# A change to a kernel

A Trainium2 kernel in raw Bass. Each change is traced through the code before it is run; then its result is given, and at the end why.

## The inputs

From the reference program:

~~~python
D_MODEL = 1024
BATCH = 1
SEQ = 256
DEPTH = 1
CHUNK = 64
CONV_A_GROUPS = 8
CONV_A_GROUP_DIM = D_MODEL // 16
CONV_A_DIM = CONV_A_GROUPS * CONV_A_GROUP_DIM
CONV_A_WIDTH = 3
DN_HEADS = 4
DN_HEAD_DIM = D_MODEL // 8
DN_DIM = DN_HEADS * DN_HEAD_DIM
DN_CONV_WIDTH = 4
MIX_DIM = CONV_A_DIM + DN_DIM
IN_PROJ_DIM = 3 * CONV_A_DIM + 4 * DN_DIM + 2 * DN_HEADS
N_GROUPS = 4
EXPERTS_PER_GROUP = 8
N_EXPERTS = N_GROUPS * EXPERTS_PER_GROUP
TOP_K = 2
EXPERT_FF = D_MODEL // 2
MOE_BLOCK = 128
EPS = 1e-6
DEPTH_2 = 2
N_EVEN = (DEPTH_2 + 1) // 2
N_ODD = DEPTH_2 // 2
RET_HEADS = 4
RET_DV = D_MODEL // 2 // RET_HEADS
RET_DK = RET_DV
ROPE_BASE = 10000.0
GLA_HEADS = 4
GLA_DV = D_MODEL // 2 // GLA_HEADS
GLA_DK = GLA_DV // 2
GLA_RANK = 16
GLA_TAU = 16.0
AB_IN = sum(AB_SIZES)
HGRN_DK = 128
HGRN_HEADS = D_MODEL // HGRN_DK
HGRN_DV = D_MODEL // HGRN_HEADS
C_IN = 4 * D_MODEL
D_FF = ((8 * D_MODEL // 3 + 255) // 256) * 256
N_EXPERTS_2 = 8
_drawn_inputs = setup_inputs
def setup_inputs(seed=0):
    out = dict(first_inputs(seed))
    for name, value in second_inputs(seed + 1).items():
        if name != "x":
            out[name + "_2"] = value
    return out
def setup_inputs(seed=0):
    import zlib
    import numpy as np
    out = dict(_drawn_inputs(seed))
    spreads = {}
    factors = {'norm_mix_g_2': 2.91,
     'norm_ffn_g_2': 9.13,
     'final_norm_g_2': 8.076,
     'gla_b_a2_2': 4.074,
     'ret_norm_g_2': 22.853,
     'gla_norm_g_2': 8.0,
     'hgrn_lb_logits_2': 8.0,
     'hgrn_norm_g_2': 30.417}
    for name, (base, spread) in spreads.items():
        noise = np.random.default_rng([zlib.crc32(name.encode()), seed]).standard_normal(out[name].shape)
        drawn = base * np.exp(spread * noise) if base else spread * noise
        out[name] = __import__('jax').numpy.asarray(drawn.astype(out[name].dtype))
    for name, factor in factors.items():
        out[name] = (out[name] * factor).astype(out[name].dtype)
    return out
~~~

## The kernel

This version passes the check below. Parts that the changes do not touch are left out, as marked.

~~~python
from contextlib import ExitStack
import concourse.bass as bass
from concourse import mybir
import numpy as np
F32 = mybir.dt.float32
F32R = mybir.dt.float32r
I32 = mybir.dt.int32
ALU = mybir.AluOpType
ACT = mybir.ActivationFunctionType
AX_X = mybir.AxisListType.X
EXP_LN = "natural_log_exp_and_others"
P = 128
T = 256
NT = T // P
D = 1024
KC = D // P
# ... lines 17 to 20 left out
PIECE = 4096
SLOTS = 7
DENSE_SLOTS = 5
# ... lines 24 to 27 left out
C_EYE, C_GROUP, C_CAUSAL, C_BEFORE, C_IOTA, C_ROT = (n * P for n in range(6))
# ... lines 29 to 36 left out
CONSTS = C_SMALL_END
# ... lines 38 to 60 left out
        both = p // (2 * s) == f // (2 * s)
# ... lines 62 to 72 left out
class Steps:
    def __init__(self, sem, label, known, found):
        self.sem, self.label, self.known, self.found, self.n = sem, label, known, found, 0
# ... lines 76 to 79 left out
        assert (self.label, what) not in self.found, (self.label, what)
        self.found[self.label, what] = self.n
    def at(self, what):
        return self.sem, self.known[self.label, what] if self.known else 1
    def last(self, back=0):
        return self.sem, self.n - back
def program(nc, known, A):
    found = {}
    ctx = ExitStack()
    with ctx:
        def sb(name, shape, dt=F32):
            return ctx.enter_context(nc.sbuf_tensor(name, shape, dt))
        def sem(name):
            return ctx.enter_context(nc.semaphore(name))
        def steps(label):
            return Steps(sem(label), label, known, found)
# ... lines 96 to 100 left out
        ring, ring_r = two_views("ring", [P, SLOTS, PIECE], [PIECE] * SLOTS)
        xT = sb("xT", [P, KC, T])
        hT = sb("hT", [P, KC, T])
        consts = sb("consts", [P, CONSTS])
# ... lines 105 to 111 left out
        psum = ctx.enter_context(nc.psum_tensor("psum", [P, 8, 512], F32))
        eye = consts[:, C_EYE:C_EYE + P]
        group_ones = consts[:, C_GROUP:C_GROUP + P]
        causal = consts[:, C_CAUSAL:C_CAUSAL + P]
        before = consts[:, C_BEFORE:C_BEFORE + P]
# ... lines 117 to 123 left out
        def carve_r(at, n):
            part = 0
            while at >= ARENA_CUTS[part]:
                at -= ARENA_CUTS[part]
                part += 1
            assert at + n <= ARENA_CUTS[part]
            return arena_r[part][:, at:at + n]
        def bank(b, n=1):
            return psum[:, b:b + n, :].rearrange("p b c -> p (b c)")
# ... lines 133 to 140 left out
        loaded_small = sem("loaded_small")
        loaded_consts = sem("loaded_consts")
        loaded_x = sem("loaded_x")
        landed = {part: [sem(f"{part}_landed_{s}") for s in range(SLOTS)]
                  for part in ("one", "moe1", "two", "moe2")}
        loaded_positions = sem("loaded_positions")
        out_written = sem("out_written")
        stages = ("mix1", "route1", "mix2", "ffn", "hgrn", "route2", "final")
        V = {s: steps(f"{s}_vector") for s in stages}
        S = {s: steps(f"{s}_scalar") for s in stages}
        E = {s: steps(f"{s}_tensor") for s in stages}
        G = {s: steps(f"{s}_pool") for s in stages}
        moe_sems = {}
        for m in ("moe1", "moe2"):
            moe_sems[m] = {w: sem(f"{m}_{w}") for w in (
# ... lines 156 to 163 stand in the diff
            return w[r0:r0 + k * P, :].rearrange("(k p) n -> p k n", p=P), k, D
        w_in, w_out = A["w_in"][0], A["w_out"][0]
        ab_in, ab_out = A["ab_w_in_2"][0], A["ab_w_out_2"][0]
        c_in, c_out = A["c_w_in_2"][0], A["c_w_out_2"][0]
        ffn_g, ffn_u, ffn_d = A["ffn_w_gate_2"][0], A["ffn_w_up_2"][0], A["ffn_w_down_2"][0]
        FF = ffn_g.shape[1]
        FFC = FF // 256
        ONE = [("q", cols(w_in, 1536)), ("k", cols(w_in, 2048)), ("v", cols(w_in, 2560)),
# ... lines 172 to 181 left out
        for half in range(2):
# ... lines 183 to 186 left out
        def piece(part, name):
            n = order[part].index(name)
            before_ = [order[part][m] for m in range(n % DENSE_SLOTS, n + 1, DENSE_SLOTS)]
            slot = slot_of(part, name)
            return (ring[:, slot, :], landed[part][slot],
                    sum(32 if x.startswith("ffn_gu") else 16 for x in before_))
        def slot_of(part, name):
            return order[part].index(name) % DENSE_SLOTS
        def last_in(part, slot):
            return [name for name in order[part] if slot_of(part, name) == slot][-1]
        def piece_used(name):
            stage = ("mix1" if name in order["one"] else "ffn" if name.startswith("ffn") else
                     "hgrn" if name[0] == "h" or name.startswith("out3") else "mix2")
            return E[stage].at(f"{name}_1")
# ... lines 201 to 208 stand in the diff
        for u in range(1, UNITS):
            MOE2_ORDER += [("g", u), ("u", u), ("d", u - 1)]
        MOE2_ORDER += [("d", UNITS - 1)]
        NP2 = len(MOE2_ORDER)
        TURNS2 = NP2 // SLOTS
        assert NP2 % SLOTS == 0
        tail_at = HC * 10
# ... lines 216 to 218 left out
        def _(sp):
            sp.dma_start(xT[:, :, :], A["xT"]).then_inc(loaded_x, 16)
            sp.dma_start(small[:, :], A["small"]).then_inc(loaded_small, 16)
            def send(view, slot, landed_sem):
                src, k, n = view
                sp.dma_start(ring[:, slot, 0:k * n].rearrange("p (k n) -> p k n", n=n), src)\
                    .then_inc(landed_sem, 16)
            def send_part(part, pieces, wait_before=None, after_first=None):
                for n, (name, view) in enumerate(pieces):
                    if n == DENSE_SLOTS and after_first:
                        after_first()
                    if part == "one" and n == 1:
                        sp.dma_start(consts[:, :], A["consts"]).then_inc(loaded_consts, 16)
                    slot = slot_of(part, name)
                    if n >= DENSE_SLOTS:
                        sp.wait_ge(*piece_used(pieces[n - DENSE_SLOTS][0]))
                    elif wait_before is not None:
                        wait_before(slot)
                    if name.startswith("ffn_gu"):
                        for half, (src, k, w) in enumerate(view):
                            sp.dma_start(ring[:, slot, :].rearrange("p (k a n) -> p k a n", a=2, n=256)[:, :, half, :],
                                         src).then_inc(landed[part][slot], 16)
# ... lines 241 to 246 left out
            for s in (0, 1, 4, 5, 2, 3):
                sp.wait_ge(*piece_used(last_in("one", s) if s < DENSE_SLOTS else "z"))
                w, k, n = ((wg1, KC, FF1), (wu1, KC, FF1), (wd1, 4, D))[s // 2]
                send((w[s % 2].rearrange("(p k) n -> p k n", p=P), k, n), s, landed["moe1"][s])
            sp.wait_ge(*V["route1"].at("trips"))
            trips1 = sp.value_load(trips[0:1, 0:1], min_val=PAIRS, max_val=PAIRS * PASSES1)
            pair_reg = sp.alloc_register("pair")
            with sp.Fori(1, trips1) as i:
                sp.reg_alu(pair_reg, i, PAIRS - 1, op=ALU.bitwise_and)
                pair = sp.snap(pair_reg, min_val=0, max_val=PAIRS - 1)
                expert = [sp.snap(pair * 2 + x, min_val=x, max_val=NE1 - 2 + x) for x in range(2)]
                for s in range(6):
                    sp.wait_ge(moe_sems["moe1"]["up_done" if s < 4 else "down_done"], i + 1)
                    send(moe1_piece(expert[s % 2], s), s, landed["moe1"][s])
            def after_moe1(slot):
                if slot < 6:
                    sp.wait_ge(moe_sems["moe1"]["up_done" if slot < 4 else "down_done"], trips1 + 1)
            def positions():
                sp.wait_ge(moe_sems["moe1"]["spread_added"], trips1 * 4 + 5)
                sp.dma_start(a_pos, A["positions"]).then_inc(loaded_positions, 16)
            send_part("two", TWO, after_moe1, positions)
# ... lines 268 to 281 stand in the diff
                if m < SLOTS:
                    sp.wait_ge(*piece_used(last_in("two", slot) if slot < DENSE_SLOTS else "hg1"))
                else:
                    sp.wait_ge(*moe2_used(0, m))
                send(moe2_piece(0, m), slot, landed["moe2"][slot])
            sp.wait_ge(*V["route2"].at("trips"))
            trips2 = sp.value_load(trips[0:1, 1:2], min_val=NE2, max_val=NE2 * PASSES2)
            expert_reg = sp.alloc_register("expert")
            with sp.Fori(1, trips2) as i:
                sp.reg_alu(expert_reg, i, NE2 - 1, op=ALU.bitwise_and)
                e = sp.snap(expert_reg, min_val=0, max_val=NE2 - 1)
# ... lines 293 to 300 stand in the diff
                sp.dma_start(A["out"][:, ks, :], hT[:, ks, :]).then_inc(out_written, 16)
            sp.wait_ge(out_written, 32)
        SQ = carve(0, KC * T)
        RSTD = carve(KC * T, T)
        def norm_scalar(act, st, tag, waits):
            s = S[st]
            for half in range(2):
# ... lines 308 to 314 left out
            nc.scalar.activation(RSTD, bank(7)[:, 0:T], ACT.Ln, bias=eps_col, scale=1.0 / D).then_inc(*s.step())
# ... lines 316 to 340 left out
        def three(out, a, b, start, stop, **kw):
            (ah, al), (bh, bl) = a, b
            nc.tensor.matmul(out, ah, bh, start=start, stop=False, **kw)
            nc.tensor.matmul(out, ah, bl, start=False, stop=False, **kw)
            return nc.tensor.matmul(out, al, bh, start=False, stop=stop, **kw)
        tok = [ring_r[TOKENS][:, n * KC * T:(n + 1) * KC * T].rearrange("p (k t) -> p k t", t=T) for n in range(2)]
        w_hi = ring_r[HIS][:, :].rearrange("p (k n) -> p k n", n=512)
        def tokens_hi(act, st, tag="h"):
            for half in range(2):
                act.wait_ge(*V[st].at(tag if half else f"{tag}_first"))
                ks = slice(4 * half, 4 * half + 4)
                nc.scalar.activation(tok[0][:, ks, :], hT[:, ks, :], ACT.Copy).then_inc(*S[st].step())
# ... lines 353 to 364 left out
        def weights_hi_of(act, st, part, name, quarters, before=None):
# ... lines 366 to 368 left out
            for q in quarters:
# ... lines 370 to 372 left out
                nc.scalar.activation(w_hi[:, :, c], w[:, :, c], ACT.Copy).then_inc(*S[st].step())
                S[st].name(f"{name}_hi{q}")
        def weights_lo_of(pool, st, part, name, quarters=range(4)):
            w = ring[:, slot_of(part, name), :].rearrange("p (k n) -> p k n", n=512)
            lo = ring_r[slot_of(part, name)][:, :].rearrange("p (k n) -> p k n", n=512)
# ... lines 378 to 383 left out
        def project(pe, st, part, name, free, quarters=range(4)):
            lo = ring_r[slot_of(part, name)][:, :].rearrange("p (k n) -> p k n", n=512)
# ... lines 386 to 404 left out
        def project_rows(pe, st, part, name, free, quarters=range(4)):
            lo = ring_r[slot_of(part, name)][:, :].rearrange("p (k n) -> p k n", n=512)
# ... lines 407 to 786 left out
        def mixer1_vector(dve):
# ... lines 788 to 923 left out
            for n in range(1, len(LEVELS)):
                last = n == len(LEVELS) - 1
                for half in range(2):
# ... lines 927 to 931 left out
                    nc.vector.tensor_tensor(m1_Y[:, c], m1_Y[:, c], bank(half), ALU.subtract).then_inc(*v.step())
# ... lines 933 to 937 left out
            for c in range(NCH):
                t, off = c // 2, (c % 2) * CH
                if c:
                    dve.wait_ge(*e.at(f"vp{c}"))
                    u = per_head(m1_u)[off:off + CH, :, t * P:(t + 1) * P]
                    nc.vector.tensor_tensor(u, u, bank(4)[off:off + CH, :].rearrange("p (h n) -> p h n", n=P),
                                            ALU.subtract).then_inc(*v.step())
                    v.name(f"vn{c}")
                if c < NCH - 1:
# ... lines 947 to 949 left out
                    for h in range(H4):
# ... lines 951 to 953 left out
                        else:
                            nc.vector.scalar_tensor_tensor(m1_S[c % 2][:, hs], m1_S[(c - 1) % 2][:, hs],
                                                           m1_g[:, 100 + 4 * h + c:101 + 4 * h + c], bank(5)[:, hs],
                                                           ALU.mult, ALU.add).then_inc(*v.step())
# ... lines 958 to 975 left out
        r_hrow = carve(2400, NT * D)
        r_base = 2400 + NT * D
        o_Xg, o_silu, o_hid, o_hidT, o_y = (r_base, r_base + 1024, r_base + 1536, r_base + 2048, r_base + 2560)
        x_Xg, x_silu, x_hid, x_hidT, x_y = (carve(o_Xg, 1024), carve(o_silu, 512), carve(o_hid, 512),
                                            carve(o_hidT, 512), carve(o_y, 1024))
        r_base += 3584
        x_pick, x_share, x_shareT = (carve(r_base + 256 * n, 256) for n in range(3))
        r_base += 768
        r_base += 560
        r_work = carve(r_base, 1024)
        HALF = PIECE // 2
        class Moe:
            def __init__(self, name, st, part, per, slots, experts, units, groups, gain, router, cell, tables):
# ... lines 989 to 995 stand in the diff
                self.slot, self.gate = (carve(tables + n * NT * self.width, NT * self.width)
                                        .rearrange("p (t c) -> p t c", t=NT) for n in range(2))
            def by_pass(self, table):
                at = slice(self.per, self.per + self.passes * self.experts)
                return table[:, :, at].rearrange("p t (s n) -> p t s n", s=self.passes)
            def trip_count(self, eng):
                return eng.value_load(self.cell, min_val=self.iters, max_val=self.iters * self.passes)
            def banks(self, u):
                return (0, 1) if u % 2 == 0 else (4, 5)
        M1 = Moe("moe1", "route1", "moe1", 2, C1, NE1, 1, 4, param("ffn_g", 8), param("router1", 288), 0,
                 r_base + 1024)
        M2 = Moe("moe2", "route2", "moe2", 1, C2, NE2, UNITS, 0, param("ffn2_g", 8, 8), param("router2", 64), 1,
                 r_base - 560)
# ... lines 1009 to 1036 left out
        def route_scalar(act, m, waits):
# ... lines 1038 to 1041 left out
            for t in range(NT):
                for half in range(2):
                    act.wait_ge(*e.at(f"hrow{t}{half}"))
                    row = r_hrow[:, t * D:(t + 1) * D]
                    if m.groups:
                        nc.scalar.activation(row.rearrange("p (k b c) -> p k b c", k=KC, b=KC)[:, :, 4 * half:4 * half + 4, :],
                                             bank(2 * t + half).rearrange("p (b c k) -> p k b c", b=4, k=KC),
                                             ACT.Copy).then_inc(*s.step())
                    else:
                        nc.scalar.activation(row[:, half * 512:half * 512 + 512], bank(2 * t + half),
                                             ACT.Copy).then_inc(*s.step())
# ... lines 1053 to 1061 left out
        def route_vector(dve, m):
# ... lines 1063 to 1069 left out
            def do(ins):
                ins.then_inc(*v.step())
# ... lines 1072 to 1155 left out
        def moe_tensor(pe, m):
            sem_, per, C = m.sem, m.per, m.slots
            s, v = S[m.st], V[m.st]
            def gather(i):
                pe.wait_ge(sem_["pick_ready"], i + 2)
                pe.wait_ge(sem_["gathered_kept"], i + 1)
                for k in range(KC):
                    for t in range(NT):
                        mm = nc.tensor.matmul(bank(7)[:, k * PC:(k + 1) * PC],
                                              r_hrow[:, t * D + k * P:t * D + (k + 1) * P],
                                              x_pick[:, t * PC:(t + 1) * PC], start=(t == 0), stop=(t == NT - 1))
                mm.then_inc(sem_["gathered"], 1)
# ... lines 1168 to 1172 left out
                pe.wait_ge(sem_["gathered_kept"], i + 2)
                pe.wait_ge(sem_["hidden_done"], i + 1)
# ... lines 1175 to 1180 left out
                mm.then_inc(sem_["up_done"], 1)
            def share_transposed(i):
                pe.wait_ge(sem_["share_ready"], i + 2)
                pe.wait_ge(sem_["spread_added"], i * 4 + 1)
# ... lines 1185 to 1188 left out
                pe.wait_ge(sem_["y_kept"], i + 1)
                pe.wait_ge(sem_["shareT_kept"], i + 2)
                for r in range(4):
                    if r >= 2:
                        pe.wait_ge(sem_["spread_added"], i * 4 + r)
# ... lines 1194 to 1197 left out
                    mm.then_inc(sem_["spread_done"], 1)
            def down(i):
                pe.wait_ge(sem_["hidden_done"], i + 2)
                pe.wait_ge(sem_["hiddenT_kept"], i + 1)
# ... lines 1202 to 1205 left out
                pe.wait_ge(sem_["y_kept"], i + 1)
                pe.wait_ge(sem_["hiddenT_kept"], i + 2)
# ... lines 1208 to 1214 left out
                mm.then_inc(sem_["down_done"], 1)
# ... lines 1216 to 1231 left out
        def moe_scalar(act, m):
            sem_ = m.sem
            v = V[m.st]
            def silu(i):
                act.wait_ge(sem_["up_done"], i + 2)
                act.wait_ge(sem_["hidden_done"], i + 1)
                nc.scalar.activation(q_silu.rearrange("p (f c) -> p f c", f=4),
                                     bank(0)[0:PC, :].rearrange("p (c f) -> p f c", f=4), ACT.Silu)\
                    .then_inc(sem_["silu_done"], 1)
            def keep_share(i):
                act.wait_ge(sem_["shareT_done"], i + 2)
                act.wait_ge(sem_["spread_done"], i * 4 + 1)
                nc.scalar.activation(q_shareT, bank(4)[0:PC, 0:T], ACT.Copy).then_inc(sem_["shareT_kept"], 1)
            def keep_gathered(i):
                act.wait_ge(sem_["gathered"], i + 2)
                nc.scalar.activation(q_Xg, bank(7), ACT.Copy).then_inc(sem_["gathered_kept"], 1)
            def keep_hidden(i):
                act.wait_ge(sem_["hiddenT_done"], i + 2)
                act.wait_ge(sem_["down_done"], i + 1)
                nc.scalar.activation(q_hidT.rearrange("p (f c) -> p f c", f=4),
                                     bank(6).rearrange("p (f c) -> p f c", f=4)[:, :, 0:PC], ACT.Copy)\
                    .then_inc(sem_["hiddenT_kept"], 1)
            for w in ("silu_done", "shareT_kept", "gathered_kept", "hiddenT_kept", "y_kept"):
                act.sem_inc(sem_[w], 1)
# ... lines 1256 to 1258 left out
            with act.Fori(0, n) as i:
# ... lines 1260 to 1263 left out
                act.wait_ge(sem_["down_done"], i + 2)
                act.wait_ge(sem_["spread_done"], i * 4 + 5)
                nc.scalar.activation(q_y[:, 0:512], bank(2)[0:PC, :], ACT.Copy)
                nc.scalar.activation(q_y[:, 512:1024], bank(2)[PC:2 * PC, :], ACT.Copy).then_inc(sem_["y_kept"], 1)
            keep_share(n)
            return n
        def moe_vector(dve, m):
            sem_, per, C = m.sem, m.per, m.slots
            def pick(i):
                for t in range(NT):
                    for x in range(per):
                        ins = nc.vector.tensor_scalar(pick_block(x_pick, t, x), consts[:, C_IOTA:C_IOTA + C],
                                                      m.slot[:, t, bass.ds(i * per + (per + x), 1)], None, ALU.is_equal)
                ins.then_inc(sem_["pick_ready"], 1)
            def share(i):
                for t in range(NT):
                    for x in range(per):
                        col = bass.ds(i * per + x, 1)
                        ins = nc.vector.tensor_scalar(pick_block(x_share, t, x, P), consts[:, C_IOTA:C_IOTA + C],
                                                      m.slot[:, t, col], m.gate[:, t, col], ALU.is_equal, ALU.mult)
                ins.then_inc(sem_["share_ready"], 1)
            def hidden(i):
                dve.wait_ge(sem_["silu_done"], i + 2)
                dve.wait_ge(sem_["hiddenT_done"], i + 1)
                nc.vector.tensor_tensor(q_hid.rearrange("p (f c) -> p f c", f=4),
                                        q_silu.rearrange("p (f c) -> p f c", f=4),
                                        bank(0)[PC:2 * PC, :].rearrange("p (c f) -> p f c", f=4), ALU.mult)\
                    .then_inc(sem_["hidden_done"], 1)
            def add_spread(i):
                for r in range(4):
                    dve.wait_ge(sem_["spread_done"], i * 4 + r + 2)
                    x = xT[:, 2 * r:2 * r + 2, :]
                    nc.vector.tensor_tensor(x, x, bank(5 - r % 2).rearrange("p (b t) -> p b t", t=T), ALU.add)\
                        .then_inc(sem_["spread_added"], 1)
            for w in ("pick_ready", "share_ready", "hidden_done", "spread_added"):
                dve.sem_inc(sem_[w], 1)
            pick(0)
            nc.vector.memset(x_share, 0.0)
            nc.vector.memset(x_hid, 0.0)
            nc.vector.memset(q_y, 0.0).then_inc(sem_["start"], 1)
            dve.wait_ge(sem_["start"], 1)
            n = m.trip_count(dve)
            with dve.Fori(0, n) as i:
                dve.wait_ge(sem_["shareT_done"], i + 1)
                share(i)
                dve.wait_ge(sem_["gathered"], i + 2)
                pick(i + 1)
                add_spread(i)
                hidden(i)
            dve.wait_ge(sem_["shareT_done"], n + 1)
            share(n)
# ... lines 1315 to 1516 stand in the diff
            def hidden(i, u):
# ... lines 1518 to 1565 stand in the diff
        c_S = [carve(HC * 7, 512), carve(HC * 7 + 512, 512)]
        y_cat = carve(HC * 8, KC * T)
        c_small = carve(HC * 20, 128)
        c_decay = c_small[:, 0:16]
        c_retk = c_small[:, 16:24]
        c_lb, c_omlb = c_small[:, 24:32], c_small[:, 32:40]
        NL = len(LEVELS)
# ... lines 1573 to 1615 left out
        def gated_difference(dve, x, n):
# ... lines 1617 to 1621 left out
            nc.vector.tensor_tensor(x.w[n % 2].rearrange("p (b i) -> p b i", i=2 * size), g,
                                    g[:, :, size - 1:size].to_broadcast([P, x.N // (2 * size), 2 * size]),
                                    ALU.subtract).then_inc(*v.step())
            v.name(f"{x.tag}d{n}")
        def scaled_queries(dve, x, w, scale=1.0):
            v = V[x.st]
            if x.padded:
                for par in range(2):
                    ins = nc.vector.scalar_tensor_tensor(
# ... lines 1631 to 1917 left out
        def mixer2_pool(pool):
            def lo(name, quarters=range(4)):
# ... lines 1920 to 2022 left out
        F_HI = 4
        def ffn_unit(n):
# ... lines 2025 to 2028 left out
            hi = carve_r(f_hi_at + (n % F_HI) * HALF, HALF)
# ... lines 2030 to 2038 left out
        def ffn_tensor(pe):
# ... lines 2040 to 2042 left out
            def gate_or_up(n, a, c):
                _, lo, hi, _, name = ffn_unit(n)
# ... lines 2045 to 2053 left out
            def down(n, c):
                _, lo, hi, _, name = ffn_unit(n)
# ... lines 2056 to 2079 left out
        def ffn_scalar(act):
            st = "ffn"
            e, s, v = E[st], S[st], V[st]
            def split(n):
                src, _, hi, landed_at, _ = ffn_unit(n)
                act.wait_ge(*landed_at)
                if n >= F_HI:
                    act.wait_ge(*e.at(ffn_unit(n - F_HI)[4]))
                nc.scalar.activation(hi, src, ACT.Copy).then_inc(*s.step())
                s.name(f"w_hi{n}")
# ... lines 2090 to 2112 left out
        def ffn_weights_lo(dve, n):
            src, lo, hi, _, _ = ffn_unit(n)
# ... lines 2115 to 2153 left out
        for half in range(2):
# ... lines 2155 to 2232 left out
        def hgrn_pool(pool):
            def lo(name, quarters=range(4)):
# ... lines 2235 to 2357 left out
            final_scalar(act, [(moe_sems["moe2"]["spread_added"], n * 4 + x) for x in (3, 5)])
# ... lines 2359 to 2415 left out
    core = {"target_bir_lowering": False, "num_devices": 1, "dynamic_dma_scratch_size": 1024}
# ... lines 2417 to 2422 left out
~~~

## The check

Each version is built for the chip and then run in the instruction-level simulator with its race detector on. The run must end, and the outputs must be finite and agree with the reference within bounds. A version can fail by a data race, a semaphore race, a deadlock, NaN or inf, wrong values, a read of memory that it has not written, or a refusal by the build. The simulator fills memory that was never written with NaN and refuses most reads of bytes that still belong to an earlier tile.

## Change 1, to the kernel above

~~~diff
--- before.py
+++ after.py
@@ -156,8 +156,9 @@
                 "gate_done", "up_done", "silu_done", "hidden_done", "hiddenT_done", "hiddenT_kept",
                 "down_done", "y_kept", "shareT_done", "shareT_kept", "spread_done", "spread_added",
                 "gathered", "gathered_kept", "pick_ready", "share_ready", "start")}
-        gathered_lo, hiddenT_lo = sem("moe2_gathered_lo"), sem("moe2_hiddenT_lo")
-        weights_hi, weights_lo = sem("moe2_weights_hi"), sem("moe2_weights_lo")
+        more_done = sem("moe2_more_done")
+        for w in ("silu_more_done", "y_more_kept"):
+            moe_sems["moe2"][w] = sem(f"moe2_{w}")
         def cols(w, c0, n=512):
             return w[:, c0:c0 + n].rearrange("(k p) n -> p k n", p=P), KC, n
         def rows(w, r0, k):
@@ -201,8 +202,8 @@
         NE1, NE2, FF1, FF2 = 32, 8, 512, 3584
         PAIRS = NE1 // 2
         UNITS = FF2 // 512
-        C1, C2 = 32, 128
-        PASSES1, PASSES2 = T // C1, T // C2
+        C1, C2 = 32, 96
+        PASSES1, PASSES2 = T // C1, -(-T // C2)
         wg1, wu1, wd1 = A["w_gate"][0], A["w_up"][0], A["w_down"][0]
         wg2, wu2, wd2 = A["moe_w_gate_2"][0], A["moe_w_up_2"][0], A["moe_w_down_2"][0]
         MOE2_ORDER = [("g", 0), ("u", 0)]
@@ -268,14 +269,15 @@
             def moe2_piece(e, m):
                 what, u = MOE2_ORDER[m]
                 if what == "d":
-                    return (wd2[bass.ds(e, 1), u * 512:(u + 1) * 512, :] if not isinstance(e, int)
-                            else wd2[e:e + 1, u * 512:(u + 1) * 512, :]).rearrange("e (k p) n -> p (e k) n", p=P), 4, D
+                    w = (wd2[bass.ds(e, 1), u * 512:(u + 1) * 512, :] if not isinstance(e, int)
+                         else wd2[e:e + 1, u * 512:(u + 1) * 512, :])
+                    return w.rearrange("e (h p c) n -> p (e h) (c n)", h=2, p=P), 2, 2 * D
                 w = wg2 if what == "g" else wu2
                 return (w[bass.ds(e, 1), :, u * 512:(u + 1) * 512] if not isinstance(e, int)
                         else w[e:e + 1, :, u * 512:(u + 1) * 512]).rearrange("e (k p) n -> p (e k) n", p=P), KC, 512
             def moe2_used(i, m):
                 what, u = MOE2_ORDER[m - SLOTS]
-                sem_ = moe_sems["moe2"][{"g": "gate_done", "u": "up_done", "d": "down_done"}[what]]
+                sem_ = moe_sems["moe2"]["down_done"] if what == "d" else more_done
                 return sem_, i * UNITS + (u + 2 - (UNITS if m < SLOTS else 0))
             for m in (1, 2, 3, 5, 6, 4, 0, *range(SLOTS, NP2)):
                 slot = m % SLOTS
@@ -293,8 +295,6 @@
                 for m in range(NP2):
                     sp.wait_ge(*moe2_used(i, m))
                     send(moe2_piece(e, m), m % SLOTS, landed["moe2"][m % SLOTS])
-            sp.wait_ge(*moe2_used(trips2, 0))
-            send(moe2_piece(0, 0), 0, landed["moe2"][0])
             for half, name in enumerate(("h_first", "h")):
                 sp.wait_ge(*V["final"].at(name))
                 ks = slice(4 * half, 4 * half + 4)
@@ -989,7 +989,7 @@
                 self.name, self.st, self.part, self.per, self.slots = name, st, part, per, slots
                 self.experts, self.units, self.groups, self.gain, self.router = experts, units, groups, gain, router
                 self.n_router = experts + groups
-                self.iters, self.passes = experts // per, T // slots
+                self.iters, self.passes = experts // per, -(-T // slots)
                 self.width = experts * self.passes + 2 * per
                 self.cell = trips[0:1, cell:cell + 1]
                 self.sem = moe_sems[name]
@@ -1315,202 +1315,187 @@
             dve.wait_ge(sem_["spread_added"], n * 4 + 1)
             add_spread(n)
             return n
-        HALVES = 2 * NP2
-        z_XgH, z_XgL = carve_r(o_Xg, 1024), carve_r(0, 1024)
-        z_hidH, z_hidL = carve_r(o_hidT, 512), carve_r(1024, 512)
-        hi_at = r_base + 1024
-        HI_BUFS = 5
-        def hi_buffer(j):
-            b = j % HI_BUFS if j < 2 * HI_BUFS else (j - 2 * HI_BUFS) % (HI_BUFS - 1)
-            return b, carve_r(hi_at + b * HALF, HALF)
+        MAIN, MORE = 64, 32
+        z_Xg, z_hidT = x_Xg[:, 0:KC * C2], x_hidT[:, 0:4 * C2]
+        z_silu, z_silu2 = x_silu[:, 0:256], x_silu[0:2 * MORE, 256:512]
+        z_hid, z_hid2 = x_hid[:, 0:256], x_hid[:, 256:512]
         def moe2_landed(i, m):
             return landed["moe2"][m % SLOTS], i * (16 * TURNS2) + 16 * (1 + m // SLOTS)
-        def moe2_products_done(i, m):
-            what, u = MOE2_ORDER[m]
-            return moe_sems["moe2"][{"g": "gate_done", "u": "up_done", "d": "down_done"}[what]], i * UNITS + u + 2
         def moe2_tensor(pe):
             m = M2
-            sem_, U = m.sem, UNITS
+            sem_, U, C = m.sem, UNITS, C2
             e, s, v = E[m.st], S[m.st], V[m.st]
             def gather(i):
                 pe.wait_ge(sem_["pick_ready"], i + 2)
                 for r in range(2):
                     for k in range(4 * r, 4 * r + 4):
                         for t in range(NT):
-                            mm = nc.tensor.matmul(bank(7 - 2 * r)[:, (k % 4) * P:(k % 4 + 1) * P],
+                            mm = nc.tensor.matmul(bank(6 + r)[:, (k % 4) * C:(k % 4 + 1) * C],
                                                   r_hrow[:, t * D + k * P:t * D + (k + 1) * P],
-                                                  x_pick[:, t * P:(t + 1) * P], start=(t == 0), stop=(t == NT - 1))
+                                                  x_pick[:, t * C:(t + 1) * C], start=(t == 0), stop=(t == NT - 1))
                     mm.then_inc(sem_["gathered"], 1)
             def gate_or_up(i, what, u):
                 m_ = MOE2_ORDER.index((what, u))
-                out = bank(m.banks(u)["gu".index(what)])
-                for half in range(2):
-                    j = 2 * m_ + half
-                    pe.wait_ge(weights_lo, i * HALVES + j + 1)
-                    hi = hi_buffer(j)[1].rearrange("p (k n) -> p k n", n=512)
-                    lo = ring_r[m_ % SLOTS][:, half * HALF:(half + 1) * HALF].rearrange("p (k n) -> p k n", n=512)
-                    for q in range(4):
-                        k = 4 * half + q
-                        x = slice(k * P, (k + 1) * P)
-                        mm = three(out, (z_XgH[:, x], z_XgL[:, x]), (hi[:, q, :], lo[:, q, :]), k == 0, k == KC - 1)
+                pe.wait_ge(*moe2_landed(i, m_))
+                w = ring[:, m_ % SLOTS, :].rearrange("p (k h n) -> p k h n", k=KC, h=2)
+                at = "gu".index(what) * 256
+                for k in range(KC):
+                    for h in range(2):
+                        mm = nc.tensor.matmul(bank(u % 2)[h * MAIN:(h + 1) * MAIN, at:at + 256],
+                                              z_Xg[:, k * C:k * C + MAIN], w[:, k, h, :],
+                                              start=(k == 0), stop=(k == KC - 1))
                 mm.then_inc(sem_["gate_done" if what == "g" else "up_done"], 1)
+            def gate_up_more(i, u):
+                w = [ring[:, MOE2_ORDER.index((what, u)) % SLOTS, :].rearrange("p (k h n) -> p k h n", k=KC, h=2)
+                     for what in "gu"]
+                at = (u % 2) * 256
+                for k in range(KC):
+                    for n in range(4):
+                        mm = nc.tensor.matmul(bank(2)[n * MORE:(n + 1) * MORE, at:at + 256],
+                                              z_Xg[:, k * C + MAIN:(k + 1) * C], w[n // 2][:, k, n % 2, :],
+                                              start=(k == 0), stop=(k == KC - 1))
+                mm.then_inc(more_done, 1)
             def share_transposed(i):
                 pe.wait_ge(sem_["share_ready"], i + 2)
                 pe.wait_ge(sem_["spread_added"], i * 4 + 1)
                 for t in range(NT):
-                    mm = nc.tensor.transpose(bank(4)[:, t * P:(t + 1) * P], x_share[:, t * P:(t + 1) * P], eye)
+                    mm = nc.tensor.transpose(bank(6)[:, t * P:(t + 1) * P], x_share[:, t * P:(t + 1) * P], eye)
                 mm.then_inc(sem_["shareT_done"], 1)
             def spread_back(i):
                 pe.wait_ge(sem_["y_kept"], i + 1)
+                pe.wait_ge(sem_["y_more_kept"], i + 1)
                 pe.wait_ge(sem_["shareT_kept"], i + 2)
                 for r in range(4):
                     if r >= 2:
                         pe.wait_ge(sem_["spread_added"], i * 4 + r)
                     for j in range(2):
                         k = 2 * r + j
-                        mm = nc.tensor.matmul(bank(5 - r % 2)[:, j * T:(j + 1) * T], x_y[:, k * P:(k + 1) * P],
+                        mm = nc.tensor.matmul(bank(7 - r % 2)[:, j * T:(j + 1) * T], x_y[:, k * P:(k + 1) * P],
                                               x_shareT, start=True, stop=True)
                     mm.then_inc(sem_["spread_done"], 1)
             def hidden_transposed(i, u):
                 pe.wait_ge(sem_["hidden_done"], i * U + u + 2)
-                pe.wait_ge(hiddenT_lo, i * U + u + 1)
-                for f in range(4):
-                    mm = nc.tensor.transpose(bank(6)[:, f * P:(f + 1) * P], x_hid[:, f * P:(f + 1) * P], eye)
+                pe.wait_ge(sem_["hiddenT_kept"], i * U + u + 1)
+                for n, a in enumerate((z_hid, z_hid2)):
+                    for c in range(2):
+                        at = n * 256 + c * P
+                        mm = nc.tensor.transpose(bank(3)[:, at:at + P], a[:, c * P:(c + 1) * P], eye)
                 mm.then_inc(sem_["hiddenT_done"], 1)
             def down(i, u):
                 m_ = MOE2_ORDER.index(("d", u))
                 if u == 0:
                     pe.wait_ge(sem_["y_kept"], i + 1)
-                pe.wait_ge(hiddenT_lo, i * U + u + 2)
-                for half in range(2):
-                    j = 2 * m_ + half
-                    pe.wait_ge(weights_lo, i * HALVES + j + 1)
-                    hi = hi_buffer(j)[1].rearrange("p (f n) -> p f n", n=D)
-                    lo = ring_r[m_ % SLOTS][:, half * HALF:(half + 1) * HALF].rearrange("p (f n) -> p f n", n=D)
-                    for q in range(2):
-                        f = 2 * half + q
-                        x = slice(f * P, (f + 1) * P)
-                        for c in range(2):
-                            n = slice(c * 512, (c + 1) * 512)
-                            mm = three(bank(2 + c), (z_hidH[:, x], z_hidL[:, x]), (hi[:, q, n], lo[:, q, n]),
-                                       u == 0 and f == 0, u == U - 1 and f == 3)
+                    pe.wait_ge(sem_["y_more_kept"], i + 1)
+                pe.wait_ge(sem_["hiddenT_kept"], i * U + u + 2)
+                pe.wait_ge(*moe2_landed(i, m_))
+                w = ring[:, m_ % SLOTS, :].rearrange("p (h c n) -> p h c n", h=2, c=2)
+                first, last = (0, 0), (1, 1)
+                for rows_, n, b, at in ((MAIN, 512, 4, 0), (MORE, 256, 5, 2 * P)):
+                    for f in ((0, 0), (0, 1), (1, 0), (1, 1)):
+                        h, c = f
+                        x = at + c * 2 * rows_ + h * rows_
+                        for q in range(D // n):
+                            mm = nc.tensor.matmul(bank(b)[q * rows_:(q + 1) * rows_, 0:n], z_hidT[:, x:x + rows_],
+                                                  w[:, h, c, q * n:(q + 1) * n],
+                                                  start=(u == 0 and f == first), stop=(u == U - 1 and f == last))
                 mm.then_inc(sem_["down_done"], 1)
             for w in ("gate_done", "up_done", "shareT_done", "spread_done", "gathered", "hiddenT_done", "down_done"):
                 pe.sem_inc(sem_[w], 1)
+            pe.sem_inc(more_done, 1)
             pe.wait_ge(*v.at("trips"))
             n = m.trip_count(pe)
             pe.wait_ge(*s.at("hrow"))
             gather(0)
             pe.wait_ge(sem_["start"], 1)
             with pe.Fori(0, n) as i:
-                pe.wait_ge(gathered_lo, i * 2 + 3)
-                pe.wait_ge(sem_["silu_done"], i * U + 1)
+                pe.wait_ge(sem_["gathered_kept"], i * 2 + 3)
                 gate_or_up(i, "g", 0)
                 share_transposed(i)
-                pe.wait_ge(sem_["hidden_done"], i * U + 1)
                 gate_or_up(i, "u", 0)
                 spread_back(i)
+                gate_up_more(i, 0)
                 for u in range(1, U):
-                    if u == 1:
-                        pe.wait_ge(sem_["spread_added"], i * 4 + 5)
-                    else:
-                        pe.wait_ge(sem_["silu_done"], i * U + u)
                     gate_or_up(i, "g", u)
                     hidden_transposed(i, u - 1)
-                    if u > 1:
-                        pe.wait_ge(sem_["hidden_done"], i * U + u)
                     gate_or_up(i, "u", u)
                     down(i, u - 1)
+                    gate_up_more(i, u)
+                pe.wait_ge(sem_["spread_added"], i * 4 + 5)
+                gather(i + 1)
                 hidden_transposed(i, U - 1)
-                gather(i + 1)
                 down(i, U - 1)
             share_transposed(n)
             spread_back(n)
-        def moe2_steps(i, split, at_step):
-            for p in range(NP2):
-                nxt = (i, p + 1) if p + 1 < NP2 else (i + 1, 0)
-                before_, between, after_ = at_step.get(p, ([], [], []))
-                for f in before_:
-                    f()
-                split(*nxt, 0)
-                for f in between:
-                    f()
-                split(*nxt, 1)
-                for f in after_:
-                    f()
         def moe2_scalar(act):
             m = M2
             sem_, U = m.sem, UNITS
             v = V[m.st]
-            def split(i, m_, half, first=False):
-                j = 2 * m_ + half
-                if half == 0:
-                    act.wait_ge(*moe2_landed(i, m_))
-                if not first:
-                    users = [q for q in range(HALVES) if hi_buffer(q)[0] == hi_buffer(j)[0]]
-                    at = users.index(j)
-                    if at > 0:
-                        act.wait_ge(*moe2_products_done(i, users[at - 1] // 2))
-                    elif users[-1] >= HALVES - 4:
-                        act.wait_ge(*moe2_products_done(i - 1, users[-1] // 2))
-                nc.scalar.activation(hi_buffer(j)[1], ring[:, m_ % SLOTS, half * HALF:(half + 1) * HALF],
-                                     ACT.Copy).then_inc(weights_hi, 1)
+            def by_column(ap):
+                return ap.rearrange("p (f c) -> p c f", c=2)
             def silu(i, u):
                 act.wait_ge(sem_["gate_done"], i * U + u + 2)
                 act.wait_ge(sem_["hidden_done"], i * U + u + 1)
-                nc.scalar.activation(x_silu, bank(m.banks(u)[0]), ACT.Silu).then_inc(sem_["silu_done"], 1)
+                nc.scalar.activation(z_silu.rearrange("p (c f) -> p c f", c=2), by_column(bank(u % 2)[:, 0:256]),
+                                     ACT.Silu).then_inc(sem_["silu_done"], 1)
+            def silu_more(i, u):
+                act.wait_ge(more_done, i * U + u + 2)
+                at = (u % 2) * 256
+                nc.scalar.activation(z_silu2.rearrange("p (c f) -> p c f", c=2),
+                                     by_column(bank(2)[0:2 * MORE, at:at + 256]), ACT.Silu)\
+                    .then_inc(sem_["silu_more_done"], 1)
             def keep_share(i):
                 act.wait_ge(sem_["shareT_done"], i + 2)
                 act.wait_ge(sem_["spread_done"], i * 4 + 1)
-                nc.scalar.activation(x_shareT, bank(4)[:, 0:T], ACT.Copy).then_inc(sem_["shareT_kept"], 1)
-            def keep_gathered(i, r):
-                act.wait_ge(sem_["gathered"], i * 2 + 2 + r)
-                nc.scalar.activation(z_XgH[:, r * 512:(r + 1) * 512], bank(7 - 2 * r), ACT.Copy)\
-                    .then_inc(sem_["gathered_kept"], 1)
+                nc.scalar.activation(x_shareT, bank(6)[:, 0:T], ACT.Copy).then_inc(sem_["shareT_kept"], 1)
+            def keep_gathered(i):
+                for r in range(2):
+                    act.wait_ge(sem_["gathered"], i * 2 + 2 + r)
+                    nc.scalar.activation(z_Xg[:, r * 4 * C2:(r + 1) * 4 * C2], bank(6 + r)[:, 0:4 * C2], ACT.Copy)\
+                        .then_inc(sem_["gathered_kept"], 1)
             def keep_hidden(i, u):
                 act.wait_ge(sem_["hiddenT_done"], i * U + u + 2)
                 act.wait_ge(sem_["down_done"], i * U + u + 1)
-                nc.scalar.activation(z_hidH, bank(6), ACT.Copy).then_inc(sem_["hiddenT_kept"], 1)
+                nc.scalar.activation(z_hidT[:, 0:256], bank(3)[:, 0:256], ACT.Copy)
+                nc.scalar.activation(z_hidT[:, 256:384].rearrange("p (c f) -> p c f", c=2),
+                                     bank(3)[:, 256:512].rearrange("p (c f) -> p c f", c=2)[:, :, 0:2 * MORE],
+                                     ACT.Copy).then_inc(sem_["hiddenT_kept"], 1)
             def keep_y(i):
                 act.wait_ge(sem_["down_done"], i * U + U + 1)
                 act.wait_ge(sem_["spread_done"], i * 4 + 5)
-                nc.scalar.activation(x_y, bank(2, 2), ACT.Copy).then_inc(sem_["y_kept"], 1)
-            for w in ("silu_done", "shareT_kept", "gathered_kept", "hiddenT_kept", "y_kept"):
+                for h in range(2):
+                    ins = nc.scalar.activation(x_y[0:MAIN, h * 512:(h + 1) * 512], bank(4)[h * MAIN:(h + 1) * MAIN, :],
+                                               ACT.Copy)
+                ins.then_inc(sem_["y_kept"], 1)
+            for w in ("silu_done", "silu_more_done", "shareT_kept", "gathered_kept", "hiddenT_kept", "y_kept"):
                 act.sem_inc(sem_[w], 1)
-            for half in range(2):
-                split(0, 0, half, first=True)
             act.wait_ge(*v.at("trips"))
             n = m.trip_count(act)
-            for r in range(2):
-                keep_gathered(0, r)
+            keep_gathered(0)
             with act.Fori(0, n) as i:
-                work = {1: ([], [lambda: keep_share(i), lambda: silu(i, 0)], [])}
+                silu(i, 0)
+                keep_share(i)
+                silu_more(i, 0)
                 for u in range(1, U):
-                    work[3 * u] = ([], [lambda u=u: keep_hidden(i, u - 1), lambda u=u: silu(i, u)], [])
-                work[NP2 - 1] = ([lambda: keep_hidden(i, U - 1)],
-                                 [lambda: keep_gathered(i + 1, 0), lambda: keep_gathered(i + 1, 1)],
-                                 [lambda: keep_y(i)])
-                moe2_steps(i, split, work)
+                    silu(i, u)
+                    keep_hidden(i, u - 1)
+                    silu_more(i, u)
+                keep_gathered(i + 1)
+                keep_hidden(i, U - 1)
+                keep_y(i)
             keep_share(n)
             return n
         def moe2_vector(dve):
             m = M2
-            sem_, U = m.sem, UNITS
-            def split(i, m_, half):
-                j = 2 * m_ + half
-                dve.wait_ge(weights_hi, i * HALVES + j + 1)
-                at = slice(half * HALF, (half + 1) * HALF)
-                nc.vector.tensor_tensor(ring_r[m_ % SLOTS][:, at], ring[:, m_ % SLOTS, at],
-                                        hi_buffer(j)[1].bitcast(F32), ALU.subtract).then_inc(weights_lo, 1)
+            sem_, U, C = m.sem, UNITS, C2
             def pick(i):
                 for t in range(NT):
-                    ins = nc.vector.tensor_scalar(x_pick[:, t * P:(t + 1) * P], consts[:, C_IOTA:C_IOTA + P],
+                    ins = nc.vector.tensor_scalar(x_pick[:, t * C:(t + 1) * C], consts[:, C_IOTA:C_IOTA + C],
                                                   m.slot[:, t, bass.ds(i + 1, 1)], None, ALU.is_equal)
                 ins.then_inc(sem_["pick_ready"], 1)
             def share(i):
                 dve.wait_ge(sem_["shareT_done"], i + 1)
                 for t in range(NT):
-                    ins = nc.vector.tensor_scalar(x_share[:, t * P:(t + 1) * P], consts[:, C_IOTA:C_IOTA + P],
+                    ins = nc.vector.tensor_scalar(x_share[:, t * P:t * P + C], consts[:, C_IOTA:C_IOTA + C],
                                                   m.slot[:, t, bass.ds(i, 1)], m.gate[:, t, bass.ds(i, 1)],
                                                   ALU.is_equal, ALU.mult)
                 ins.then_inc(sem_["share_ready"], 1)
@@ -1518,48 +1503,48 @@
                 dve.wait_ge(sem_["silu_done"], i * U + u + 2)
                 dve.wait_ge(sem_["up_done"], i * U + u + 2)
                 dve.wait_ge(sem_["hiddenT_done"], i * U + u + 1)
-                nc.vector.tensor_tensor(x_hid, x_silu, bank(m.banks(u)[1]), ALU.mult).then_inc(sem_["hidden_done"], 1)
-            def rest_of_hidden(i, u):
-                dve.wait_ge(sem_["hiddenT_kept"], i * U + u + 2)
-                nc.vector.tensor_tensor(z_hidL, bank(6), z_hidH.bitcast(F32), ALU.subtract).then_inc(hiddenT_lo, 1)
-            def rest_of_gathered(i, r):
-                dve.wait_ge(sem_["gathered_kept"], i * 2 + r + 2)
-                x = slice(r * 512, (r + 1) * 512)
-                nc.vector.tensor_tensor(z_XgL[:, x], bank(7 - 2 * r), z_XgH[:, x].bitcast(F32), ALU.subtract)\
-                    .then_inc(gathered_lo, 1)
+                nc.vector.tensor_tensor(z_hid.rearrange("p (c f) -> p c f", c=2),
+                                        z_silu.rearrange("p (c f) -> p c f", c=2),
+                                        bank(u % 2)[:, 256:512].rearrange("p (f c) -> p c f", c=2), ALU.mult)
+                dve.wait_ge(sem_["silu_more_done"], i * U + u + 2)
+                at = (u % 2) * 256
+                nc.vector.tensor_tensor(z_hid2[0:2 * MORE, :].rearrange("p (c f) -> p c f", c=2),
+                                        z_silu2.rearrange("p (c f) -> p c f", c=2),
+                                        bank(2)[2 * MORE:4 * MORE, at:at + 256].rearrange("p (f c) -> p c f", c=2),
+                                        ALU.mult).then_inc(sem_["hidden_done"], 1)
             def add_spread(i):
                 for r in range(4):
                     dve.wait_ge(sem_["spread_done"], i * 4 + r + 2)
                     x = xT[:, 2 * r:2 * r + 2, :]
-                    nc.vector.tensor_tensor(x, x, bank(5 - r % 2).rearrange("p (b t) -> p b t", t=T), ALU.add)\
+                    nc.vector.tensor_tensor(x, x, bank(7 - r % 2).rearrange("p (b t) -> p b t", t=T), ALU.add)\
                         .then_inc(sem_["spread_added"], 1)
-            def next_pick(i):
+            def keep_y(i):
+                dve.wait_ge(sem_["down_done"], i * U + U + 1)
+                dve.wait_ge(sem_["spread_done"], i * 4 + 5)
+                for q in range(4):
+                    ins = nc.vector.tensor_copy(x_y[MAIN:C, q * 256:(q + 1) * 256],
+                                                bank(5)[q * MORE:(q + 1) * MORE, 0:256])
+                ins.then_inc(sem_["y_more_kept"], 1)
+            for w in ("pick_ready", "share_ready", "hidden_done", "spread_added", "y_more_kept"):
+                dve.sem_inc(sem_[w], 1)
+            pick(0)
+            nc.vector.memset(x_share, 0.0)
+            nc.vector.memset(x_hid, 0.0)
+            nc.vector.memset(x_y, 0.0).then_inc(sem_["start"], 1)
+            dve.wait_ge(sem_["start"], 1)
+            n = m.trip_count(dve)
+            with dve.Fori(0, n) as i:
+                share(i)
                 dve.wait_ge(sem_["gathered"], i * 2 + 3)
                 pick(i + 1)
-            for w in ("pick_ready", "share_ready", "hidden_done", "spread_added"):
-                dve.sem_inc(sem_[w], 1)
-            dve.sem_inc(gathered_lo, 1)
-            dve.sem_inc(hiddenT_lo, 1)
-            pick(0)
-            nc.vector.memset(x_y, 0.0).then_inc(sem_["start"], 1)
-            for half in range(2):
-                split(0, 0, half)
-            n = m.trip_count(dve)
-            for r in range(2):
-                rest_of_gathered(0, r)
-            with dve.Fori(0, n) as i:
-                work = {0: ([lambda: share(i)], [], []),
-                        1: ([], [lambda: next_pick(i)], []),
-                        2: ([lambda: add_spread(i), lambda: hidden(i, 0)], [], [])}
-                for u in range(1, U):
-                    work[3 * u] = ([], [lambda u=u: rest_of_hidden(i, u - 1)], [])
-                    work[3 * u + 1] = ([], [lambda u=u: hidden(i, u)], [])
-                work[NP2 - 1] = ([lambda: rest_of_hidden(i, U - 1)],
-                                 [lambda: rest_of_gathered(i + 1, 0), lambda: rest_of_gathered(i + 1, 1)], [])
-                moe2_steps(i, split, work)
+                add_spread(i)
+                for u in range(U):
+                    hidden(i, u)
+                keep_y(i)
             share(n)
             dve.wait_ge(sem_["spread_added"], n * 4 + 1)
             add_spread(n)
+            return n
         c_w = [carve(0, HC), carve(HC, HC)]
         c_qt, c_kt, c_AT = (carve(HC * n, HC) for n in (2, 3, 4))
         c_kd = [carve(HC * 5, HC), carve(HC * 6, HC)]
~~~

### Trace

1. The hunks in order:
 - Semaphores: the four lo/hi ones go; `more_done`, `silu_more_done` and `y_more_kept` arrive.
 - `C2` goes from 128 to 96, and `PASSES2` becomes 3.
 - The down-weight view becomes `[128, 2, 2048]`; gate and up slots are released by `more_done`.
 - The tail resend of piece 0 goes.
 - `passes` rounds up.
 - The moe2 bodies are replaced: plain F32 matmuls, gate and up sharing `bank(u % 2)`, the 32-row remainder in bank 2, transposes in bank 3, down in banks 4 and 5, gather, share and spread in banks 6 and 7.

2. Capacity. `-(-256 // 96)` = 3, so 8 to 24 trips; width = 8*3+2 = 26. Two tables take 2*2*26 = 104 columns inside the 560 reserved. The last `pick(i + 1)` at i = 23 reads column 25, the last one. For M1, `-(-256 // 32)` = 8, as before. The code that fills the slot table is left out.

3. Does the down layout match? Gate column h*256+n lands on partition h*64+token. `by_column` sends n = 2f+c to column c*128+f. After transposing, row f and column c*128+h*64+token correspond to weight row h*256+2f+c. The view `"e (h p c) n -> p (e h) (c n)"` gives exactly that row. For the remainder, `keep_hidden` compacts each 128-column block to 64, giving 256+c*64+h*32, which is `x`. It agrees.

4. Unwritten bytes. `z_hid2` gets rows 0:64 only; `nc.vector.memset(x_hid, 0.0)` covers rows 64:128 before the transposes. `x_share` columns 96:128 and `x_y` rows 96:128 are also memset, and `start` is waited for by PE before its loop. `z_silu2` is read only on the 64 rows written.

5. Ring traffic. Order: g0 u0 g1 u1 d0 g2 u2 d1 g3 ... u6 d5 d6; 21 pieces in 7 slots. m = 7 replaces g0 and waits `more_done` >= i*7+2; the initial increment is 1 and `gate_up_more(i, 0)` makes 2. m = 9 replaces g1 and waits for 3. For m = 0 in the next trip, index -7 is g5: i*7+5+2-7 = 7 at i = 1, reached by unit 5 of trip 0. `gate_up_more` is the last reader of both slots, so the release is right. Landed counts are 48 per trip, as `16 * TURNS2` says. With the splitters gone, nobody wants the tail resend.

6. Can the loop lock? Trip 0: PE does g0, the share transpose (share_ready 2), u0, then `spread_back` on y_kept 1, y_more_kept 1 and shareT_kept 2. ACT does silu(0), then keep_share. DVE does share, pick on gathered 3, add_spread, hidden(0). Then more0 permits silu_more and hidden. For u = 1, hidden_transposed(0) needs hidden_done 2, keep_hidden(0) needs hiddenT_done 2, down(0) needs hiddenT_kept 2. At the end, gather precedes the last transpose and ACT keeps in the same order. `spread_added` >= 5 is met after four adds on the initial 1. No cycle appears; unit 3 has the same pattern.

7. Bank 2 alternates halves: could `gate_up_more(i, u)` write one half while unit u-1 is still read from the other? It follows `down(i, u - 1)`, which waits `hiddenT_kept` >= i*U+u+1. That follows hidden_transposed(u-1), which waits for hidden(u-1), which follows silu_more(u-1). Both readers are finished. Closed.

8. Banks 6 and 7: gather(i+1) waits `spread_added` i*4+5, so the adds have left them; share_transposed in the next trip follows `gathered_kept` (i+1)*2+3. Spread r = 1 writes bank 6 only after shareT_kept. Banks 4 and 5 have ACT on one and DVE on the other, and down(u = 0) waits for both kept counts. Ordered.

9. Banks 0 and 1: gate goes to `bank(u % 2)[..., 0:256]` and up to columns 256:512 of the same bank. After g, PE increments `gate_done`; ACT runs `silu(i, u)`, reading `bank(u % 2)[:, 0:256]`. What holds `gate_or_up(i, "u", u)` back until that read is over? Its only wait is `pe.wait_ge(*moe2_landed(i, m_))`, a DMA count. For u = 0 the neighbour before it is `share_transposed(i)`, waiting `share_ready` and `spread_added`, neither dependent on silu(0). For u = 3 it is `hidden_transposed(i, 2)`, waiting `hidden_done` and `hiddenT_kept` of earlier units; silu(3) is issued only after hidden(2), the same point at which PE is let go. For u = 6 the same holds.

10. The removed block held `pe.wait_ge(sem_["silu_done"], i * U + u)`, and `m.banks(u)` gave gate and up different banks, (0, 1) or (4, 5). In the new PE body no line names `silu_done`. `hidden` waits for it, but on DVE and after `up_done`, too late to hold up.

11. Does disjointness of the columns save it? The Trainium skill's PSUM page says that a TensorE write and a ScalarE read of one bank and one 32-partition quadrant collide even at disjoint columns, with no arbitration by the hardware. Here both touch all four quadrants: gate and up each write h = 0 and h = 1, and silu reads 128 partitions. Timing allows overlap: on unit 0 only two transposes separate g from u, while silu runs 256 columns on ACT. If u0 has landed, the up matmuls run beside that read.

12. Other operand checks: output partitions start at 0/64 with 64 columns, or at 0/32/64/96 with 32, as the column-tile rule wants. Groups interleaved in a bank occupy separate quadrants, so one `start` does not clear another's bits. The up group's `start` clears bits over finished gate data, leaving values intact. DVE products take one PSUM input each. No GpSimd or DMA access to PSUM was added.

13. Weighing: layouts, counts, slot releases and initial values close. The one open access is silu's read of `bank(u % 2)` against the up writes into that bank, unordered on every unit and trip. The forecast is a PSUM bank conflict reported as a race; the remaining doubt is whether the detector judges by bank or by bytes, since the bytes are disjoint and the values would come out right.

Verdict before the run: it fails with a data race (chance of passing: 42 in 100).

### Result

The version failed with a data race.

~~~text
PsumBankConflict: PSUM bank conflict (core 0): Activation READ(psum) and the earlier PE WRITE(psum) both use PSUM bank 0, partitions 0-31, and nothing orders them: the earlier instruction is PE instruction #5983 and engine Activation is only synchronized with PE instructions through #5972.
Prior Instruction I-5768 :  PE Matmult out=[dt.float32@psum_set+256:[[4096, 64], [1, 256]]] in=[dt.float32@ring_set+6144:[[28672, 128], [1, 256]], dt.float32@arena_set+4832:[[20700, 128], [1, 64]]] start_tensor_calc=False stop_tensor_calc=False tile_size=(128, 64) tile_position=(0, 0) 
Current Instruction I-7423 : ACT Activation wait:S[moe2_hidden_done]>=R[Activation_tmp_7420] out=[dt.float32@arena_set+5472:[[20700, 128], [1, 256]]] in=[dt.float32@psum_set:[[4096, 128], [1, 2], [2, 128]], 0, 1, 0] func=ActivationFunctionType.Silu  update:S[moe2_silu_done]++1
~~~

## Trying a fix

Step 9 found this fault. Activation I-7423 is `silu` reading `bank(0)`; PE I-5768, output at psum offset 256, is an up matmul. ACT is synchronized only through PE #5972; the conflicting instruction is #5983. Separate banks for gate and up remove the sharing without another wait.

~~~diff
--- before.py
+++ after.py
@@ -1339,8 +1339,8 @@
                 pe.wait_ge(*moe2_landed(i, m_))
                 w = ring[:, m_ % SLOTS, :].rearrange("p (k h n) -> p k h n", k=KC, h=2)
-                at = "gu".index(what) * 256
+                b = "gu".index(what)
                 for k in range(KC):
                     for h in range(2):
-                        mm = nc.tensor.matmul(bank(u % 2)[h * MAIN:(h + 1) * MAIN, at:at + 256],
+                        mm = nc.tensor.matmul(bank(b)[h * MAIN:(h + 1) * MAIN, 0:256],
                                               z_Xg[:, k * C:k * C + MAIN], w[:, k, h, :],
                                               start=(k == 0), stop=(k == KC - 1))
@@ -1436,5 +1436,5 @@
                 act.wait_ge(sem_["gate_done"], i * U + u + 2)
                 act.wait_ge(sem_["hidden_done"], i * U + u + 1)
-                nc.scalar.activation(z_silu.rearrange("p (c f) -> p c f", c=2), by_column(bank(u % 2)[:, 0:256]),
+                nc.scalar.activation(z_silu.rearrange("p (c f) -> p c f", c=2), by_column(bank(0)[:, 0:256]),
                                      ACT.Silu).then_inc(sem_["silu_done"], 1)
             def silu_more(i, u):
@@ -1506,5 +1506,5 @@
                 nc.vector.tensor_tensor(z_hid.rearrange("p (c f) -> p c f", c=2),
                                         z_silu.rearrange("p (c f) -> p c f", c=2),
-                                        bank(u % 2)[:, 256:512].rearrange("p (f c) -> p c f", c=2), ALU.mult)
+                                        bank(1)[:, 0:256].rearrange("p (f c) -> p c f", c=2), ALU.mult)
                 dve.wait_ge(sem_["silu_more_done"], i * U + u + 2)
                 at = (u % 2) * 256
~~~

Gate stays in bank 0, up in bank 1. The new risk is reuse by the next unit. Gate u+1 follows `down(i, u - 1)`, whose `hiddenT_kept` wait covers the earlier `silu(i, u)`; for unit 0 `shareT_kept` covers it. Up u+1 follows `hidden_transposed(i, u)`, which waits for `hidden_done`. No count changes and no wait is added, so no new deadlock. A second fault hidden so far remains the main doubt. Chance of passing: 84 in 100.

The patched version failed with a data race.

~~~text
PsumBankConflict: PSUM bank conflict (core 0): PE WRITE(psum) and the earlier DVE READ(psum) both use PSUM bank 7, partitions 0-31, and nothing orders them: the earlier instruction is DVE instruction #1038 and engine PE is only synchronized with DVE instructions through #1037. Two engines may not access one 2048-byte PSUM bank within the same 32-partition quadrant at the same time, reads included and whether or not their bytes overlap (here partitions 0-127 on DVE and 0-127 on PE): the bank is one single-ported RAM per partition and the hardware does not arbitrate. On trn2 the NEFF runs to completion and NRT reports TRAINIUM_NC_ERROR_TYPE_PSUM_COLLISION (NRT_EXEC_COMPLETED_WITH_ERR, code 1004), a colliding read can return corrupted data and a colliding Activation or DVE write is mostly dropped; measured for every pairing of a PE write, an Activation read or write and a DVE read or write in one block, clean across quadrants and across banks. Order the two with a semaphore wait, or put them on different banks. (neuron-cc's scheduler fences such pairs, in a pass concourse does not run; 
~~~

### A second try, on top of the first

The first fault is gone; one that it hid now shows. DVE #1038 read bank 7 and PE is ordered only after #1037. Inside moe2 every reuse of bank 7 waits for its adds. After the loop `add_spread(n)` raises `spread_added` from n*4+1 to n*4+5. `final_scalar` goes ahead at n*4+3, after r = 0 and 1, while r = 2 still reads `bank(7 - r % 2)`, which is bank 7. The final norm's sum, read as `bank(7)[:, 0:T]`, is likely PE's write, released by ACT's first squares. The change moved the spread from banks 5 and 4 to 7 and 6, so the early count became unsafe. PE needs all four adds behind it. Waiting for n*4+5 in both halves supplies that; swapping 6 and 7 would only move the clash to r = 3.

~~~diff
--- before.py
+++ after.py
@@ -2341,5 +2341,5 @@
             route_scalar(act, M2, [V["hgrn"].at("x_out3_first"), V["hgrn"].at("x_out3")])
             n = moe2_scalar(act)
-            final_scalar(act, [(moe_sems["moe2"]["spread_added"], n * 4 + x) for x in (3, 5)])
+            final_scalar(act, [(moe_sems["moe2"]["spread_added"], n * 4 + x) for x in (5, 5)])
         @block.gpsimd
         def _(pool):
~~~

ACT starts the final squares only after the last add, so any PE write that follows them comes after every DVE read of banks 6 and 7. The count n*4+5 is one that the second half already waited for, and DVE reaches it without needing the final stage, so no deadlock is added. The doubt lies in the left-out final bodies: PE's write might be released by something else, or another bank reuse may show next. Chance of passing: 87 in 100.

The patched version passed the check.

The runs confirm both orders in the simulator; the patched version was not run on a chip. Both faults are cured. Try 1's "Gate stays in bank 0" is false: odd units' gate was in bank 1. Try 2 guessed the left-out norm matmuls. By that reading n*4+4 is enough for the first half, since r = 3 reads bank 6, so try 2's "PE needs all four adds behind it" is false: three are enough. The patch orders one add too many and gives up the overlap of the first squares with the last adds.

## Why change 1 failed

First fault: the PSUM page and the second message give the rule. Two engines may not access one bank and quadrant at the same time, even at disjoint columns. In the first kernel `m.banks(u)` kept gate and up apart, and PE waited for `silu_done`.

Second fault: a count taken part-way through a series of reads protects only the banks whose reads it covers. At n*4+3 half of `xT` is ready for the squares, but bank 7 still has the r = 2 read to come. Before the change that early count was harmless, because the spread used `bank(5 - r % 2)` and the norm read bank 7. The change moved the spread onto the norm's bank and left the count.

On a chip an overlap raises `PSUM_COLLISION` and corrupts reads, so it would be harmed.

The trace in hindsight. Step 9 decided the first fault: up's only wait is the DMA count, and silu reads the same bank. Step 11 supplied the bank-and-quadrant rule. Step 10 is false in "after `up_done`": `hidden` waits for `silu_done` first and for `up_done` second. Its conclusion stands for the unit's own up matmuls: `hidden` also waits for their `up_done`, so nothing behind it can hold them.

Step 13 is false in "the values would come out right" as far as a chip goes: by the PSUM page colliding readers mostly get wrong data. What the simulator would compute was not run. Its doubt "by bank or by bytes" is settled: the message judges bank and partitions.

"The one open access" in step 13 is false too. Step 8 holds for the accesses it names, but stops at the loop and the next trip. The last `add_spread(n)` and the early count in `final_scalar` were not traced, and the first run's stop hid that second fault.

The counts hold on recount: width 26, last column 25, slot waits 2, 3 and 7, landings 48 per trip. Step 2 left the table filling open because those lines are left out.

To carry over. When a change packs two matmul outputs into one PSUM bank, check that, where the two share a quadrant, a semaphore orders another engine's read of the first output either before or after the second output's matmuls, since a read and a write in one bank and quadrant conflict even at disjoint columns. When it moves a result to another bank, follow that bank into the next stage too, and check that each early count that releases a new use of that bank covers the last read of it by another engine in the quadrants used.
